# A macaron layer: feed-forward, recurrent and attention mixing, feed-forward, final norm

A Trainium2 kernel in Tile, and a series of changes to it. Each change is traced through the code, then its result is given.

Each `gemm` walks its weights in chunks of up to four 128-wide slices: SyncE loads a chunk, ScalarE rounds it to `hi`, VectorE forms the remainder `lo`, and three matmuls per slice accumulate in one PSUM bank. The first `ffn` runs beside the generator `split_early`, which stores the split last chunk of 21 `win` tiles in the DRAM tile `kept`; `fetch` later brings each back, one projection ahead, into alternating halves of an `o` tile. In `mixing_body` the list `SEQ` drives the projections, while generators for the recurrence (`prep`, `chain`), the attention and the decode rows advance at each `tick` that does not hold them. A second `ffn` and a final norm close the layer. Data and slot dependences between tiles order the engines, with `keep_in_program_order` and `high_priority` shaping the schedule.

## The inputs

The reference program's inputs, by name, type and shape:

~~~text
x_prompt: float32 [1, 256, 2048]
x_sample: float32 [8, 1, 2048]
cache_k: float32 [1, 8, 128, 4, 64]
cache_v: float32 [1, 8, 128, 4, 64]
state_wkv: float32 [1, 8, 16, 64, 64]
state_shift: float32 [1, 8, 3328]
rel_bias: float32 [32, 16]
ffn1_norm: float32 [1, 2048]
ffn1_w_gate: float32 [1, 2048, 5504]
ffn1_w_up: float32 [1, 2048, 5504]
ffn1_w_down: float32 [1, 5504, 2048]
mix_norm: float32 [1, 2048]
w_in: float32 [1, 2048, 4864]
attn_sinks: float32 [1, 16]
shift_mu: float32 [1, 3328]
decay_w0: float32 [1, 1024]
decay_w2: float32 [1, 64, 1024]
aaa_a0: float32 [1, 1024]
aaa_a2: float32 [1, 64, 1024]
gate_g2: float32 [1, 128, 1024]
key_k: float32 [1, 1024]
key_a: float32 [1, 1024]
bonus_r_k: float32 [1, 16, 64]
ln_x_w: float32 [1, 1024]
ln_x_b: float32 [1, 1024]
w_out: float32 [1, 2048, 2048]
ffn2_norm: float32 [1, 2048]
ffn2_w_gate: float32 [1, 2048, 5504]
ffn2_w_up: float32 [1, 2048, 5504]
ffn2_w_down: float32 [1, 5504, 2048]
final_norm: float32 [2048]
~~~

## The kernel

This version passes the check below. Parts that the changes do not touch are left out, as marked.

~~~python
import math
from contextlib import ExitStack, nullcontext
import numpy as np
import concourse.bass as bass
import concourse.tile as tile
from concourse import mybir
F32 = mybir.dt.float32
F32R = mybir.dt.float32r
AF = mybir.ActivationFunctionType
ALU = mybir.AluOpType
AX = mybir.AxisListType
P = 128
NP = 256
NB = 8
T = NP + NB
D = 2048
KD = 16
FF = 5504
NF = 43
NPAIR = 8
NSH = 26
NIN = 38
HALF = (slice(0, 64), slice(64, 128))
PARTS = [8, 7, 7, 7, 7, 7]
BATCH = [2, 2, 2, 2]
CH, NRAW, NHL = 4, 6, 4
NACC, NM = 3, 5
NH, NQ, NT, NLD = 16, 8, 16, 6
ROW = 320
NWARM = 11
NGM, NKR, NUV, NTT, NBT = 10, 5, 3, 2, 5
LAG = (8, 8, 5, 8)
P1 = (1, 3, 1, 1)
P2 = (2, 4, 1, 1)
TURN = 4
HOP = 3
NSTEP = 3
DWAIT = (11, 13, 13, 7)
PW = (2, 1, 3, 3, 9)
PZ = (2, 4, 2, 4)
PX = (1, 2, 1, 1)
DL = 2
XA = 3
ROWS = ((0, 96), (96, 96), (192, 72))
ALPHA = math.exp(-0.5)
LKV = 26
AHEAD = [*range(3, 20), *range(26, 30)]
SEQ = [('b', 0), ('b', 1), ('b', 2), ('kv', 0), ('kv', 1), ('kv', 2), ('kv', 3), ('q', 0), ('q', 1), ('q', 2), ('q', 3), ('b', 3), ('q', 4), ('q', 5), ('q', 6), ('q', 7)]
PASS = [[0, 1, 2, 3], [8, 9, 10, 11, 12, 13, 14, 15], [4, 5, 6, 7]]
VG1, VGM, VG2, VGF = 0, 16, 32, 48
VMU, VKK, VKA, VA0, VRK, VLW, VLB, VSK, VSD = 64, 90, 98, 106, 114, 122, 130, 138, 154
NVEC = 155
CID, CBO, CCM, CMK = 0, 128, 256, 384
def body(tc, I, O):
    nc = tc.nc
    V, A, G, TE, SP = nc.vector, nc.scalar, nc.gpsimd, nc.tensor, nc.sync
    cnt = [0]
    big = [None]
    def uid(s):
        cnt[0] += 1
        return f"{s}{cnt[0]}"
    def tt(e, out, a, b, op):
        return e.tensor_tensor(out=out, in0=a, in1=b, op=op)
    def stt(out, a, s, b, op0, op1):
        return V.scalar_tensor_tensor(out=out, in0=a, scalar=s, in1=b, op0=op0, op1=op1)
    def ts(e, out, a, s1, op0, s2=None, op1=None):
        k = {} if op1 is None else dict(op1=op1)
        e.tensor_scalar(out=out, in0=a, scalar1=s1, scalar2=s2, op0=op0, **k)
    def act(out, in_, f, **k):
        return A.activation(out=out, in_=in_, func=f, **k)
    def bc(ap, shape):
        return ap.broadcast_to(list(shape))
    def mm(out, lhsT, rhs, start=True, stop=True, **k):
        return TE.matmul(out, lhsT, rhs, start=start, stop=stop, **k)
    def behind(i):
        tc.add_manual_dep(i.ins, big[0].ins.name, mybir.DependencyInfo(mybir.DependencyClass.NoSync, mybir.DependencyReason.SCHED_ONLY))
        return i
    tasks = []
    def tick(hold=()):
        for g in list(tasks):
            if g not in hold and next(g, tasks) is tasks:
                tasks.remove(g)
    def drain(only, hold=()):
        while any(g in only for g in tasks):
            tick(hold)
    def spawn(g):
        tasks.append(g)
        return g
    def pause(n):
        for _ in range(n):
            yield
    with ExitStack() as ctx:
        cp = ctx.enter_context(tc.tile_pool(name="cp", bufs=1))
        sp = ctx.enter_context(tc.tile_pool(name="sp", bufs=1))
        wp = ctx.enter_context(tc.tile_pool(name="wp", bufs=1))
        pp = ctx.enter_context(tc.tile_pool(name="pp", bufs=1, space=bass.MemoryType.PSUM))
        dp = ctx.enter_context(tc.tile_pool(name="dp", bufs=1, space=bass.MemoryType.DRAM))
        cur = [None]
        def blk(tag, n, dt=F32):
            t = sp.tile([P, n * ROW + (16 if tag == "e" else 0)], dt, tag=tag, bufs=1, name=uid(tag))
            return [t[:, j * ROW:j * ROW + T] for j in range(n)]
        def pairs(*rows):
            return [(t[j], t[j - 1]) for t in rows for j in range(len(t) - 1, 0, -2)]
        def tmp(shape=(P, T), dt=F32):
            pool, n = cur[0]
            return pool.tile(list(shape), dt, tag="t", bufs=n, name=uid("t"))
        def acc():
            return pp.tile([P, 512], F32, tag="acc", bufs=NACC, name=uid("acc"))
        def mp():
            return pp.tile([P, 512], F32, tag="m", bufs=NM, name=uid("m"))
        def chunk(src, n, e, ahead=True):
            w = n * P
            with tc.high_priority() if ahead else nullcontext():
                raw = wp.tile([P, CH * P], F32, tag="raw", bufs=NRAW, name=uid("raw"))
                hi = wp.tile([P, CH * P], F32R, tag="hi", bufs=NHL, name=uid("hi"))
                lo = wp.tile([P, CH * P], F32R, tag="lo", bufs=NHL, name=uid("lo"))
                SP.dma_start(raw[:, :w], src)
                A.copy(hi[:, :w], raw[:, :w])
                tt(e, lo[:, :w], raw[:, :w], hi[:, :w].bitcast(F32), ALU.subtract)
            return hi, lo
        def gemm(ps, src, xs, step=None, rng=None, ahead=True, ready=None, kept=None):
            n = len(xs)
            for k0 in range(0, n, CH):
                k1 = min(n, k0 + CH)
                if rng and k0 not in rng:
                    continue
                hi, lo = kept if kept and k1 == n else ready or chunk(src[:, k0 * P:k1 * P], k1 - k0, V, ahead)
                for k in range(k0, k1):
                    xh, xl = xs[k]
                    c = slice((k - k0) * P, (k - k0 + 1) * P)
                    mm(ps[:, :T], hi[:, c], xh, k == 0, False)
                    mm(ps[:, :T], hi[:, c], xl, False, False)
                    big[0] = mm(ps[:, :T], lo[:, c], xh, False, k == n - 1)
                if step:
                    step()
        vec = cp.tile([P, NVEC], F32, name="vec")
        C = cp.tile([P, 512], F32, name="C")
        ss = cp.tile([P, NSH, NB], F32, name="ss")
        ones = cp.tile([P, P], F32, name="ones")
        G.memset(ones, 1.0)
        eps = cp.tile([P, 2], F32, name="eps")
        G.memset(eps[:, 0:1], 1e-5)
        G.memset(eps[:, 1:2], 64e-5)
        act(eps[:, 0:1], eps[:, 0:1], AF.Copy)
        warm = mp()
        for _ in range(NWARM):
            mm(warm[:, :P], ones, ones)
        def vc(i):
            return vec[:, i:i + 1]
        class Norm:
            def __init__(self, col, to=None, sq=None, most=2, gains=None):
                self.gains = vec[:, col:col + KD] if gains is None else gains
                self.most, self.xs, self.sums = most, [], [[], []]
                self.to, self.sq, self.free = to, sq, []
            def split(self, x, pin=False):
                k = len(self.xs)
                g = self.gains[:, k:k + 1]
                hi, lo = self.to[k]
                keep = tc.keep_in_program_order if pin else lambda i: i
                ins = keep(act(hi, x, AF.Copy, scale=g))
                keep(stt(lo, x, g, hi.bitcast(F32), ALU.mult, ALU.subtract))
                self.xs.append((hi, lo))
                return ins
# ... lines 164 to 178 left out
            def rstd(self, r):
                ps = mp()
                p = self.sums[0] + self.sums[1]
                for i, q in enumerate(p):
                    mm(ps[:, :T], ones, q, i == 0, i == len(p) - 1)
                act(r, ps[:, :T], AF.Sqrt, scale=1.0 / D, bias=eps[:, 0:1])
                V.reciprocal(r, r)
                return r
        def early(pi):
            keep = tc.keep_in_program_order
            if pi == 1:
                keep(A.dma_start(vec, I["vec"]))
                keep(A.dma_start(C, I["cst"]))
                keep(A.dma_start(ss, I["shs"]))
        copies = [(n, c, b) for n, c in (("ks", "ck"), ("vs", "cv")) for b in range(NB)]
        def copy_one():
            n, c, b = copies.pop()
            tc.keep_in_program_order(A.dma_start(O[n][b, 0:127, :], I[c][b, 1:128, :]))
        def hblock(nf):
            h = cur[0][0].tile([P, max(PARTS), 2, ROW], F32R, tag="h", bufs=2, name=uid("h"))
            return [(h[:, k, 1, :T], h[:, k, 0, :T]) for k in reversed(range(nf))]
        def ffn(nrm, xr, gu, dn, nxt, load, begin=None, side=None, ready=None, end=None):
            rstd = None
            f0 = 0
            for pi, nf in enumerate(PARTS):
# ... lines 204 to 228 left out
                for f in range(f0 + n0 if first else f0, f0 + nf):
                    pgu = [acc(), acc()]
                    if first and f == n0:
                        sq = iter(range(KD))
                        def step():
                            for k in [x for _, x in zip(range(2), sq)]:
                                nrm.square(xr[k], k % 2, True)
# ... lines 236 to 250 left out
                    for j, pg, pu in now:
                        E = V if last else G
# ... lines 253 to 258 left out
                        tt(E, u, u, s, ALU.mult)
                        hi, lo = hs[j - f0]
                        A.copy(hi, u)
                        tt(E, lo, u, hi.bitcast(F32), ALU.subtract)
                if pi == len(PARTS) - 1:
                    nrm.xs = None
                for o in range(KD):
                    ps = acc()
                    gemm(ps, dn[o, :, f0 * P:(f0 + nf) * P], hs)
                    if end and pi == len(PARTS) - 1 and o == KD - 1:
                        end(ps, xr[o])
                        continue
                    stt(xr[o], ps[:, :T], 0.5, xr[o], ALU.mult, ALU.add)
                    if pi == len(PARTS) - 1:
                        nxt(o)
                f0 += nf
        def split_early(fp):
            todo = [(I["win"][t][:, 12 * P:], [kept[i, :, e] for e in range(2)]) for i, t in enumerate(AHEAD)]
            raw, parts, keep = [], [], tc.keep_in_program_order
            while todo or raw or parts:
                if parts:
                    to, both = parts.pop()
                    for d, x in zip(to, both):
                        keep(SP.dma_start(d, x.bitcast(F32) if len(d.shape) == 2 else x.bitcast(F32).rearrange("p (k c) -> p k c", k=2)))
                if raw:
                    to, x = raw.pop()
                    hi, lo = (fp.tile([P, CH * P], F32R, tag=n, bufs=2, name=uid(n)) for n in ("eh", "el"))
                    A.copy(hi, x)
                    tt(V, lo, x, hi.bitcast(F32), ALU.subtract)
                    parts.append((to, (hi, lo)))
                if todo:
                    src, to = todo.pop(0)
                    x = fp.tile([P, CH * P], F32, tag="er", bufs=2, name=uid("er"))
                    keep(SP.dma_start(x, src))
                    raw.append((to, x))
                yield
        def first_ffn(n2):
            def load(k0):
                return n1.split(xr[k0], True)
            def nxt(o):
                n2.split(xr[o])
                n2.square(xr[o])
                A.dma_start(xsp[o], xr[o])
            with tc.tile_pool(name="f1", bufs=1) as fp:
                cur[0] = (fp, NH)
                x0 = fp.tile([P, KD + T], F32, name="x0")
                A.dma_start(x0, I["x0"])
                n1 = Norm(VG1, pairs(*xs4), ob, gains=x0[:, 0:KD])
                xr = [x0[:, KD:]]
                at = load(0)
                with tc.issue_after(at.ins):
                    first = chunk(I["gu1"][0, 0][:, 0:CH * P], CH, V, False)
                for e, j0, j1 in ((A, 1, 2), (SP, 2, 4)):
                    xg = fp.tile([P, j1 - j0, T], F32, name=uid("x"))
                    e.dma_start(xg, I["xT"][:, j0:j1, :])
                    xr += [xg[:, j] for j in range(j1 - j0)]
                def more(q):
                    xg = fp.tile([P, 4, T], F32, tag="x", bufs=3, name=uid("x"))
                    tc.keep_in_program_order(A.dma_start(xg, I["xT"][:, q * 4:q * 4 + 4, :]))
                    xr.extend(xg[:, j] for j in range(4))
                side = split_early(fp)
                ffn(n1, xr, I["gu1"], I["dn1"], nxt, load, more, side, first)
                assert next(side, side) is side
        def dec_state(fp, XR):
            n = 4
            keep = tc.keep_in_program_order
            shp = (P, n, 64)
            def bj(i):
                return bc(XR[:, i:i + 1, :], shp)
            for k in range(64 // n):
                r = slice(k * n, k * n + n)
                S, t1, t2 = (fp.tile(list(shp), F32, tag="sd", bufs=9, name=uid("sd")) for _ in range(3))
                SP.dma_start(S, I["st"][:, r, :])
                yield
                keep(tt(V, t1, bc(XR[:, 3, r].unsqueeze(2), shp), bj(4), ALU.mult))
                keep(tt(V, S, S, bj(1), ALU.mult))
                keep(tt(V, t2, bc(XR[:, 0, r].unsqueeze(2), shp), bj(2), ALU.mult))
                keep(tt(V, S, S, t2, ALU.subtract))
                keep(tt(V, S, S, t1, ALU.add))
                yield
                SP.dma_start(O["wkvs"][:, r, :], S)
        def mixing(n2, n3, XD, XR):
            with tc.tile_pool(name="mx", bufs=1) as mx:
                cur[0] = (mx, NT)
                return mixing_body(mx, n2, n3, XD, XR)
        def mixing_body(mx, n2, n3, XD, XR):
            def fix(shape, name):
                return mx.tile(list(shape), F32, name=name)
            def ring(shape, tag, bufs):
                return mx.tile(list(shape), F32, tag=tag, bufs=bufs, name=uid(tag))
            def load(src, shape):
                t = ring(shape, "ld", NLD)
                SP.dma_start(t, src)
                return t
# ... lines 353 to 362 left out
            PJ = [fix((P, 268), f"pj{i}") for i in range(3)]
# ... lines 364 to 367 left out
            for i in range(4):
                G.tensor_copy(unit[i * 32:i * 32 + 32, :], ident[i * 32:i * 32 + 32, i * 32:i * 32 + 32])
            half = fix((P, 16), "half")
            ts(V, half, vec[:, VKA:VKA + 16], 0.5, ALU.mult)
            less = fix((P, 8), "less")
            ts(V, less, half[:, 0:8], -1.0, ALU.mult, 1.0, ALU.add)
            mu = vec[:, VMU:VMU + NSH]
            ts(V, nmu, mu, -1.0, ALU.mult, 1.0, ALU.add)
            tt(V, ss, ss, bc(mu.unsqueeze(2), (P, NSH, NB)), ALU.mult)
            qd = fix((P, 2, NB, 4), "qd")
            nbat = len(BATCH)
            scr = [dp.tile([BATCH[b] * 16, 1024], F32, tag=f"sa{b}", name=f"sa{b}") for b in range(nbat)]
            mixed = [None] * 16
            have = [False]
            early = {}
            def fetch(i):
                if i >= len(AHEAD):
                    return
                if not early:
                    early[None] = sp.tile([P, 8 * ROW], F32, tag="o", bufs=1, name=uid("o"))
                x = early[None][:, 16 + i % 2 * 8 * P:16 + (i % 2 + 1) * 8 * P]
                with tc.high_priority():
                    SP.dma_start(x.rearrange("p (e c) -> p e c", e=2), kept[i])
                early[AHEAD[i]] = [x[:, e * CH * P:(e + 1) * CH * P].bitcast(F32R) for e in range(2)]
            def win(t):
                ps = acc()
                if t + 1 == AHEAD[0] or t in AHEAD:
                    fetch(AHEAD.index(t) + 1 if t in AHEAD else 0)
                gemm(ps, I["win"][t], n2.xs, tick, kept=early.get(t))
                if not have[0]:
                    n2.rstd(rs)
                    have[0] = True
                return ps
            def shifted(t, d):
                ps = win(t)
                pj = PJ[t % 3]
                with tc.high_priority():
                    tt(V, pj[:, 1:1 + T], ps[:, :T], rs, ALU.mult)
                G.tensor_copy(shc[:, t, :], pj[:, NP:NP + NB + 1])
                act(d[:, :NP], pj[:, 0:NP], AF.Copy, scale=vc(VMU + t))
                A.copy(d[:, NP:], ss[:, t, :])
                stt(d, pj[:, 1:1 + T], nmu[:, t:t + 1], d, ALU.mult, ALU.add)
                return d
            la, sgl = fix((P, T), "la"), fix((P, T), "sgl")
            class Batch:
                pass
            def c4(x):
                return x[:, :NP].rearrange("p (c t) -> p c t", c=4)
            def prep(p, bt, k, xrr, xk, xv):
                lw = load(I["lw"][p], (P, 256))
                zp = mp()
                mm(zp[:, :T], lw[0:65, 0:P], tw[0:65, :])
# ... lines 420 to 422 left out
                act(sg, zp[:, :T], AF.Tanh, scale=0.5)
                ts(G, sg, sg, 0.5, ALU.mult, 0.5, ALU.add)
                act(a, ap[:, :T], AF.Tanh, scale=0.5, bias=half[:, 8 + p:9 + p])
                kk, b = tmp(), tmp()
                act(kk, xk, AF.Copy, scale=vc(VKK + p))
                act(b, kk, AF.Square)
                yield from pause(PW[0])
                nps = mp()
                mm(nps[:, :T], bo, b)
                V.reciprocal(b, nps[:, :T])
                W, Wi = tmp((P, 4, 65)), tmp((P, 4, 64))
                V.tensor_tensor_scan(Wi.rearrange("p c t -> p (c t)"), keep, sg[:, :NP], 0.0, ALU.mult, ALU.add)
                G.memset(W[:, :, 0:1], 1.0)
                act(W[:, :, 1:65], Wi, AF.Exp, scale=-ALPHA)
                act(Wi, Wi, AF.Exp, scale=ALPHA)
                tc.keep_in_program_order(act(XD[:, 1, p, :], sg[:, NP:T], AF.Exp, scale=-ALPHA))
                G.tensor_copy(wc[:, p, :], W[:, :, 64])
                yield from pause(PW[1])
                rk = tmp((P, T + 2 * NB))
                stt(b, b, 1e24, kk, ALU.min, ALU.mult)
                stt(b, a, 1.0, b, ALU.add, ALU.mult)
                act(a, a, AF.Identity, scale=half[:, p:p + 1], bias=less[:, p:p + 1])
                kx = a
                tt(V, kx, a, xk, ALU.mult)
                stt(rk[:, :T], xrr, vc(VRK + p), kx, ALU.mult, ALU.mult)
                yield
                BK, KR = ring((P, 4, 3, 64), "bk", 2), ring((P, 3, 4, 64), "kr", NKR)
                bt.KR[k] = KR
                stt(KR[:, 0], c4(kk), -0.5, W[:, :, 0:64], ALU.mult, ALU.mult)
                tt(V, KR[:, 1], c4(xrr), W[:, :, 1:65], ALU.mult)
                s4 = (P, 4, 2, 64)
                tt(V, BK[:, :, 0:3:2, :], bc(c4(b).unsqueeze(2), s4), bc(Wi.unsqueeze(2), s4), ALU.mult)
                tt(V, BK[:, :, 1, :], c4(kx), Wi, ALU.mult)
                ts(G, XD[:, 6, p, :], kk[:, NP:T], 0.5, ALU.mult)
                for i, src in ((2, b), (3, xv), (4, kx), (5, xrr)):
                    G.tensor_copy(XD[:, i, p, :], src[:, NP:T])
                dq = rk[:, T:].rearrange("p (s b) -> p s b", s=2)
# ... lines 460 to 499 left out
                for e in range(2):
                    for h in range(2):
                        A.copy(KR[HALF[h], 0, e:4:2, :],
                               kp[HALF[e], :256].rearrange("p (c t) -> p c t", c=2)[:, :, HALF[h]])
                bp = mp()
                for c in range(4):
                    TE.transpose(bp[:, c * P:(c + 1) * P], BK[:, c, 0:2, :], ident)
                bp = bp.rearrange("p (c t) -> p c t", c=4)
                BT = ring((P, 4, P), "BT", NBT)
                A.copy(BT[:, :, HALF[0]], bp[:, :, HALF[0]])
                for h in range(2):
                    A.copy(BT[HALF[h], :, HALF[1]], bp[HALF[1 - h], :, HALF[1]])
                bt.BT[k] = BT
                yield from pause(PX[1])
                gv, dps = mp(), mp()
                for i in range(NB):
                    c, g = i // 2, i % 2
                    for h in range(2):
                        r, o = HALF[h], HALF[1 - h]
                        mm(dps[r, 2 * i:2 * i + 2], st[i // 4][r, i % 4, :], XD[r, 6:8, p, i])
                        if h == g:
                            mm(gv[r, c * 64:c * 64 + 64], bt.Gm[k][h][o, c, 0:64], bt.UV[o, c, k, r])
                A.copy(KR[:, 2], gv[:, :256].rearrange("p (c t) -> p c t", c=4))
                dv = dps[:, 0:16].rearrange("p (b s) -> p s b", s=2)
                A.copy(XD[:, 0, p, :], dv[:, 0])
                tt(G, dq, dq, XD[:, 0:4:3, p, :], ALU.mult)
                tt(V, dq[:, 0], dv[:, 1], dq[:, 0], ALU.subtract)
                tt(G, XD[:, 7, p, :], dq[:, 0], dq[:, 1], ALU.add)
                yield
                bt.left -= 1
            def newbatch(i):
                bt = Batch()
                n = BATCH[i]
                bt.i, bt.n, bt.left, bt.p0, bt.near = i, n, n, sum(BATCH[:i]), 0
                bt.KR, bt.bv = [None] * n, [None] * n
                bt.Gm = [[None, None] for _ in range(n)]
                bt.BT = [None] * n
                bt.UV = ring((P, 4, n, P), "uv", NUV)
                return bt
            def chain(bt):
                n = bt.n
                while bt.left:
                    yield
                nr = n * 16
                ng = P // nr
                nj = 32 // ng
                X = ring((ng * nr, 32, 32), "X", 1)
                Y = ring((ng * nr, nj, 32), "Xt", 1)
# ... lines 548 to 551 left out
                TT = ring((P, n * 4, 64), "TT", NTT)
# ... lines 553 to 564 left out
                YT = X[:, 0:nj, :]
                V.transpose(YT, Y)
                W, PT = ring((P, n, 3, 64), "W", 1), ring((P, n, 3, 64), "PT", 1)
                TN = PT.rearrange("p k c t -> p (k c t)")[:, :n * 128].rearrange("p (m t) -> p m t", t=32)
# ... lines 569 to 597 left out
                N = ring((P, n, 4, 64), "N", 1)
# ... lines 599 to 607 left out
                v = wb[:, :n * 256].rearrange("p (k c t) -> p k c t", k=n, c=4)
                A.copy(W, v[:, :, 1:4, :])
                v = ub[:, :n * 256].rearrange("p (k c t) -> p c k t", k=n, c=4)
                for h in range(2):
                    (A.copy, V.tensor_copy)[h](uv[HALF[h], :, :, HALF[h]], v[HALF[1 - h]])
                yield from pause(P2[bt.i])
                pb, gb = mp(), mp()
                for k in range(n):
                    for c in range(1, 4):
                        x = (k * 3 + c - 1) * 64
                        for h in range(2):
                            r, o = HALF[h], HALF[1 - h]
                            mm(pb[o, x:x + 64], W[r, k, c - 1, :], bt.BT[k][r, c, r])
                            mm(gb[r, x:x + 64], W[r, k, c - 1, :], bt.Gm[k][h][r, c, 64:128])
                v = pb[:, :n * 192].rearrange("p (k c t) -> p k c t", k=n, c=3)
                for h in range(2):
                    r = HALF[h]
                    tt(V, PT[r], v[HALF[1 - h]], bc(ident[r, r].unsqueeze(1).unsqueeze(1), (64, n, 3, 64)), ALU.add)
                v = gb[:, :n * 192].rearrange("p (k c t) -> p k c t", k=n, c=3)
                for k in range(n):
                    tt(V, bt.KR[k][:, 1, 1:4, :], v[:, k], bt.KR[k][:, 1, 1:4, :], ALU.add)
                pN, pY = mp(), mp()
                for k in range(n):
                    for c in range(4):
                        x = (k * 4 + c) * 64
                        for h in range(2):
                            r = HALF[h]
                            mm(pN[r, x:x + 64], bt.BT[k][:, c, r], uv[:, c, k, r])
                for k in range(n):
                    for c in range(4):
                        x = (k * 4 + c) * 64
                        for h in range(2):
                            mm(pY[HALF[1 - h], x:x + 64], bt.Gm[k][h][:, c, 64:128], uv[:, c, k, HALF[h]],
                               k + c == 0, c == 0, skip_group_check=True)
                tt(V, N, pN[:, :n * 256].rearrange("p (k c t) -> p k c t", k=n, c=4),
                   bc(wc[:, bt.p0:bt.p0 + n, :].unsqueeze(3), (P, n, 4, 64)), ALU.mult)
                yield from pause(PX[3])
                S = N[:, :, 0, :]
                for c in range(1, 4):
                    ps = mp()
                    for k in range(n):
                        x = (k * 4 + c) * 64
                        for h in range(2):
                            r, o = HALF[h], HALF[1 - h]
                            mm(ps[r, k * 64:k * 64 + 64], PT[r, k, c - 1, :], S[r, k])
                            mm(pY[o, x:x + 64], bt.KR[k][r, 1, c, :], S[r, k], False, True, skip_group_check=True)
                    Sn = ring((P, n, 64), "S", 3)
                    for k in range(n):
                        stt(Sn[:, k], ps[:, k * 64:k * 64 + 64], wc[:, bt.p0 + k, c:c + 1], N[:, k, c, :], ALU.mult, ALU.add)
                    S = Sn
                    yield from pause(PX[2])
                for k in range(n):
                    A.dma_start(O["wkvp"][bt.p0 + k], S[:, k])
                g2s = [load(I["g2"][bt.p0 + k], (P, P)) for k in range(n)]
                yield from gnorm(bt, pY, N, g2s)
                if len(bts) == nbat and bt is bts[-1]:
                    spawn(turned())
                yield
            def turned():
                yield from pause(TURN)
                ps, xt = mp(), mp()
                for i in range(5):
                    TE.transpose((ps, xt)[i > 3][0:64, i % 4 * P:i % 4 * P + P], XD[:, i, :, :], ident)
                yield
                for h in range(2):
                    A.copy(XR[HALF[h], 0:4], ps[0:64].rearrange("p (c t) -> p c t", c=4)[:, :, HALF[h]])
                    A.copy(XR[HALF[h], 4], xt[0:64, HALF[h]])
                yield
# ... lines 676 to 717 left out
            kvn = [None] * 2
            def kvtask(w, p, xs):
                for h in range(2):
                    r = HALF[h]
                    A.dma_start(O[("kp", "vp")[w]][p, r], xs[h % len(xs)][r, P:NP])
                    G.tensor_copy(dkv[r, w, p, :], xs[h % len(xs)][r, NP:T])
                yield
                x = xs[0]
                tp = mp()
                TE.transpose(tp[0:8, 256:384], dkv[:, w, p, :], ident)
                if w:
                    for tb in range(2):
                        TE.transpose(tp[:, tb * P:(tb + 1) * P], x[:, tb * P:(tb + 1) * P], ident)
                    Vt[p] = kvb[4 + p][:, :256].rearrange("p (c t) -> p c t", c=2)
                    A.copy(Vt[p], tp[:, :256].rearrange("p (c t) -> p c t", c=2))
                if p == 0:
                    kvn[w] = tmp((8, 256))
                A.copy(kvn[w][:, p * P:(p + 1) * P], tp[0:8, 256:384])
                if p:
                    A.dma_start(O[("ks", "vs")[w]][:, 127, :], kvn[w])
# ... lines 738 to 814 left out
            def dec_attend(att, scores):
# ... lines 816 to 854 left out
                for b in range(NB):
# ... lines 856 to 860 left out
                    if b + 2 < NB:
                        cvs.append(load(I["cv"][b + 2], (P, 256)))
                    if b % 2:
                        yield
                of = od.rearrange("p a b i -> p (a b i)")
                for h in range(2):
                    r = HALF[h]
                    tt(V, of[r], ov[r, h, :], of[r], ALU.add)
                odv[0] = od
            shifted(0, la)
            act(tw[0:64, :], la[0:64, :], AF.Tanh)
            shifted(1, sgl)
            act(sgl, sgl, AF.Tanh, scale=0.5)
            ts(G, sgl, sgl, 0.5, ALU.mult, 0.5, ALU.add)
            bat, att, bts, scores = [], [], [], []
            ob = None
            for kind, i in SEQ:
                if kind == "b":
                    bt = newbatch(i)
                    for k in range(BATCH[i]):
                        p = bt.p0 + k
                        x = [shifted(2 + 3 * p + j, tmp()) for j in range(3)]
                        spawn(prep(p, bt, k, *x))
                    bat.append(spawn(chain(bt)))
                    bts.append(bt)
                    if len(bat) == len(BATCH):
                        A.dma_start(O["sh"], shc)
                elif kind == "kv":
                    w, p = i // 2, i % 2
                    ps = win(LKV + i)
                    if w:
                        xs = (tmp(),)
                        with tc.high_priority():
                            tt(V, xs[0], ps[:, :T], rs, ALU.mult)
                    else:
                        xs = (kvb[p],)
                        kT[p] = xs[0]
                        with tc.high_priority():
                            tt(V, xs[0], ps[:, :T], rs, ALU.mult)
                    spawn(kvtask(w, p, xs))
                else:
                    ps = win(LKV + 4 + i)
                    ob = ob or blk("o", 8)
                    q = ob[i]
                    with tc.high_priority():
                        stt(q, ps[:, :T], 0.125, rs, ALU.mult, ALU.mult)
                    att.append(spawn(attend(i, q)))
                    if i % 4 == 3:
                        scores.append(spawn(dec_scores(i // 4)))
                    if len(att) == 8:
                        att.append(spawn(dec_attend(list(att), scores)))
            n2.xs = None
            xr = blk("x1", 8) + blk("x0", 8)
            for o in range(XA):
                SP.dma_start(xr[o], xsp[o])
            def split(i, to):
                hi, lo = to
                n = T if i < 8 else NP
                A.copy(hi[:, :n], mixed[i][:, :n])
                tt((G, V)[i % 2], lo[:, :n], mixed[i][:, :n], hi[:, :n].bitcast(F32), ALU.subtract)
                mixed[i] = (hi, lo)
            def need(ks):
                return [g for i, g in enumerate(bat) if any(k // 2 == i for k in ks)] + (att[:8] if max(ks) > 7 else [])
# ... lines 924 to 958 left out
        def second_ffn(n3, xr, XR):
            fin = Norm(VGF, most=3)
            def load(k):
                if k >= CH:
                    n3.split(xr[k], True)
            with tc.tile_pool(name="f2", bufs=1) as fp:
                cur[0] = (fp, NH)
                ys = [fp.tile([P, 4, T], F32, tag="y", bufs=4, name=uid("y")) for _ in range(4)]
                rt = fp.tile([P, 48], F32, name="rt")
                sq = fp.tile([P, NQ, T], F32, name="sq")
                n3.sq = fin.sq = [sq[:, j] for j in range(NQ)]
                def nxt(o):
                    fin.square(xr[o])
                    if o == 0:
                        act(rt[:, 7:8], fin.sums[0][0][:, 0:1], AF.Sqrt)
                    act(ys[o // 4][:, o % 4], xr[o], AF.Copy, scale=vc(VGF + o))
                def last(ps, x):
                    a, b = slice(0, 176), slice(176, T)
                    q = fin.free.pop(0)
                    u, w = fin.sums[0]
                    tt(G, w, w, u, ALU.add)
                    stt(x[:, a], ps[:, a], 0.5, x[:, a], ALU.mult, ALU.add)
                    stt(x[:, b], ps[:, b], 0.5, x[:, b], ALU.mult, ALU.add)
                    tt(V, q[:, b], x[:, b], x[:, b], ALU.mult)
                    act(q[:, a], x[:, a], AF.Square)
                    fin.sums[0] = [w, q]
                    act(ys[3][:, 3], x, AF.Copy, scale=vc(VGF + KD - 1))
# ... lines 986 to 993 left out
                def sums(i):
                    for j, (c, n) in enumerate(ROWS):
                        keep(mm(sm[0:n, j:j + 1], p[i][:, c:c + n], ones[:, 0:1], i + j == 0, i == 1, skip_group_check=True))
                def turns(k):
                    for _ in range(k):
                        j, o = todo.pop(0)
                        c, n = ROWS[j]
                        keep(TE.transpose(turn[j][0:n, o * P:o * P + P], ys[2][:, o, c:c + n], ident))
                def spread(to):
                    for j, (c, n) in enumerate(ROWS):
                        keep(TE.transpose(to[:, c:c + n], bc(rt[0:n, j:j + 1], (n, P)), ident[0:n, 0:n]))
# ... lines 1005 to 1010 left out
                yt = fp.tile([P, 3, 512], F32, name="yt")
# ... lines 1012 to 1018 left out
                act(y, x, AF.Copy, scale=r)
                SP.dma_start(o, y)
                r, x, y, o = ends[1]
                ts(V, y, x, r, ALU.mult)
                SP.dma_start(o, y)
                A.copy(rb, again[:, :T])
                r, x, y, o = ends[2]
                act(y, x, AF.Copy, scale=r)
                A.dma_start(o, y)
                for e, q, o, n, r in ((V, SP, 0, 1, rp[:, :T]), (V, A, 1, 3, rp[:, :T]), (G, SP, 4, 4, rb), (V, A, 12, 4, rp[:, :T])):
                    y = ys[o // 4][:, o % 4:o % 4 + n]
                    tt(e, y, y, bc(r.unsqueeze(1), (P, n, T)), ALU.mult)
                    d = min(o, 8)
                    q.dma_start(O["yT"][:, d:d + n, :], y)
        kept = dp.tile([len(AHEAD), P, 2, CH * P], F32, tag="kept", name="kept")
        xsp = [dp.tile([P, T], F32, tag=f"xsp{o}", name=f"xsp{o}") for o in range(KD)]
        xs4 = [blk(f"x{i}", 8, F32R) for i in (3, 2, 1, 0)]
        kvb, ob, yb = blk("kv", 6), blk("o", 8), blk("y", 8)
        n2, n3 = Norm(VGM, pairs(*xs4), ob), Norm(VG2)
        first_ffn(n2)
        with tc.tile_pool(name="dx", bufs=1) as dx:
            XD = dx.tile([P, 8, NPAIR, NB], F32, name="XD")
            XR = dx.tile([P, 5, 64], F32, name="XR")
            second_ffn(n3, mixing(n2, n3, XD, XR), XR)
OUTS = dict(yT=(P, 12, T), yt=(T, 512), kp=(2, P, P), vp=(2, P, P), ks=(NB, P, 256), vs=(NB, P, 256),
            wkvp=(NPAIR, P, 64), wkvs=(P, 64, 64), sh=(P, NSH, NB + 1))
def _sources():
    att, o = 1536, []
    t = lambda s: np.arange(s, s + P)
    o += [t(att + 3072), t(att + 3200)]
    for p in range(8):
        o += [t(att + j * 1024 + p * P) for j in range(3)]
    o += [t(1024), t(1152), t(1280), t(1408)]
    for q in range(8):
        o.append(_qcols(q))
    return np.concatenate(o)
def _qcols(t):
    p, i = t // 4, t % 4
    return np.concatenate([np.arange(h * 64, h * 64 + 64) for h in (8 * p + i, 8 * p + 4 + i)])
def _buckets():
    n = np.arange(0, 129)
    large = 16 + (np.log(np.maximum(n, 1) / 16.0) / math.log(8.0) * 16).astype(np.int64)
    return np.where(n < 16, n, np.minimum(large, 31))
# ... lines 1062 to 1106 left out
def unlay(o):
    y = o["yT"].transpose(2, 1, 0).reshape(T, 12 * P)
    y = np.concatenate([y[:, :8 * P], o["yt"], y[:, 8 * P:]], 1)
    kv = lambda x: np.ascontiguousarray(x.reshape(2, 2, 64, P).transpose(3, 0, 1, 2)).reshape(1, 1, P, 4, 64)
    wp = o["wkvp"].reshape(16, 64, 64).transpose(0, 2, 1)[None, None]
    ws = o["wkvs"].reshape(2, 8, NB, 64, 64).transpose(2, 1, 0, 3, 4).reshape(1, NB, 16, 64, 64)
    sh = np.empty((9, NSH * P), np.float32)
    sh[:, _sources()[:NSH * P] - 1536] = o["sh"].transpose(2, 1, 0).reshape(9, NSH * P)
    c = np.ascontiguousarray
    return (c(y[None, :NP]), c(y[NP:, None]), kv(o["kp"]), kv(o["vp"]), c(wp), c(sh[None, None, 0]),
            c(o["ks"].reshape(1, NB, P, 4, 64)), c(o["vs"].reshape(1, NB, P, 4, 64)), c(ws), c(sh[None, 1:]))
def kernel(**inputs):
    import concourse.bacc as bacc
    from concourse.bass_utils import run_bass_kernel_spmd
    arrays = layout({k: np.asarray(v) for k, v in inputs.items()})
    nc = bacc.Bacc("TRN2", target_bir_lowering=False, num_devices=1, dynamic_dma_scratch_size=1024)
    I = {k: nc.dram_tensor("in_" + k, v.shape, mybir.dt.from_np(v.dtype), kind="ExternalInput").ap()
         for k, v in arrays.items()}
    O = {k: nc.dram_tensor("out_" + k, s, F32, kind="ExternalOutput").ap() for k, s in OUTS.items()}
    with tile.TileContext(nc, schedule_with_timeline_sim=True) as tc:
        body(tc, I, O)
    r = run_bass_kernel_spmd(nc, [{"in_" + k: v for k, v in arrays.items()}], core_ids=[0])
    return unlay({k: np.asarray(r.results[0]["out_" + k]) for k in OUTS})
~~~

## The check

Each version is built for the chip and then run in the instruction-level simulator with its race detector on. The run must end, and the outputs must be finite and agree with the reference within bounds. A version can fail by a data race (a PSUM bank conflict among them), a semaphore race, a deadlock, NaN or inf, wrong values, a read of memory that it has not written, or a refusal by the build. The simulator fills memory that was never written with NaN and refuses most reads of bytes that still belong to an earlier tile. Tile gives a tile its slot at its first write; tiles of one tag take their slots in the order in which the code first writes them, while other ready work may be reordered; a deadlock over slots is found when the kernel is built.

## Change 1, to the kernel above

~~~diff
--- before.py
+++ after.py
@@ -316,9 +316,7 @@
                     xg = fp.tile([P, 4, T], F32, tag="x", bufs=3, name=uid("x"))
                     tc.keep_in_program_order(A.dma_start(xg, I["xT"][:, q * 4:q * 4 + 4, :]))
                     xr.extend(xg[:, j] for j in range(4))
-                side = split_early(fp)
-                ffn(n1, xr, I["gu1"], I["dn1"], nxt, load, more, side, first)
-                assert next(side, side) is side
+                ffn(n1, xr, I["gu1"], I["dn1"], nxt, load, more, None, first)
         def dec_state(fp, XR):
             n = 4
             keep = tc.keep_in_program_order
~~~

The change passes None instead of `split_early(fp)` as the `side` of the first `ffn` and drops the assertion that the generator is finished. Two things are to be checked: whether every block of `kept` that `fetch` loads in `mixing_body` has been written before that load, and whether `ffn` handles a `side` of None wherever it would advance the generator.

`kept` is a DRAM tile of `len(AHEAD)` = 21 blocks of `[P, 2, CH * P]`. The printed code writes it only in `split_early`, by the DMAs whose targets are `kept[i, :, e]`. That generator was created by `side = split_early(fp)`, which the diff removes, and a generator that is never created issues nothing. All 21 blocks are left without a writer.

The reader is still there. The first entry of `SEQ` calls `shifted(2, ...)`, and in `win(2)` the test `t + 1 == AHEAD[0]` holds, so `fetch(0)` issues `SP.dma_start(x.rearrange("p (e c) -> p e c", e=2), kept[0])` in effect. No write precedes it, so there is no store to `kept` to wait for, and 128 * 2 * 512 elements of memory never written are loaded: NaN in every one. `win(3)` would feed them to `gemm` as its chunk at `k0` = 12.

At the second place, `side=None` is the default in the signature of `ffn`, so None is a value the function declares. The break is the load of the first block of `kept`.

Verdict: it produces NaN or inf.

Result: the version produced NaN or inf.

~~~text
NonfiniteError: kept_90 has 131072 nan elements, 100%
~~~

## Change 2, to the kernel above

~~~diff
--- before.py
+++ after.py
@@ -274,12 +274,12 @@
                 f0 += nf
         def split_early(fp):
             todo = [(I["win"][t][:, 12 * P:], [kept[i, :, e] for e in range(2)]) for i, t in enumerate(AHEAD)]
-            raw, parts, keep = [], [], tc.keep_in_program_order
+            raw, parts = [], []
             while todo or raw or parts:
                 if parts:
                     to, both = parts.pop()
                     for d, x in zip(to, both):
-                        keep(SP.dma_start(d, x.bitcast(F32) if len(d.shape) == 2 else x.bitcast(F32).rearrange("p (k c) -> p k c", k=2)))
+                        SP.dma_start(d, x.bitcast(F32) if len(d.shape) == 2 else x.bitcast(F32).rearrange("p (k c) -> p k c", k=2))
                 if raw:
                     to, x = raw.pop()
                     hi, lo = (fp.tile([P, CH * P], F32R, tag=n, bufs=2, name=uid(n)) for n in ("eh", "el"))
@@ -289,7 +289,7 @@
                 if todo:
                     src, to = todo.pop(0)
                     x = fp.tile([P, CH * P], F32, tag="er", bufs=2, name=uid("er"))
-                    keep(SP.dma_start(x, src))
+                    SP.dma_start(x, src)
                     raw.append((to, x))
                 yield
         def first_ffn(n2):
@@ -385,7 +385,7 @@
                     return
                 if not early:
                     early[None] = sp.tile([P, 8 * ROW], F32, tag="o", bufs=1, name=uid("o"))
-                x = early[None][:, 16 + i % 2 * 8 * P:16 + (i % 2 + 1) * 8 * P]
+                x = early[None][:, i % 2 * 8 * P:(i % 2 + 1) * 8 * P]
                 with tc.high_priority():
                     SP.dma_start(x.rearrange("p (e c) -> p e c", e=2), kept[i])
                 early[AHEAD[i]] = [x[:, e * CH * P:(e + 1) * CH * P].bitcast(F32R) for e in range(2)]
~~~

The change lets the DMAs of `split_early` be reordered by removing `keep`, and starts the two halves that `fetch` fills at column 0 of the `o` tile instead of column 16. Two things are to be checked: whether the `er`, `eh`, `el` and `kept` transfers stay ordered by their data and slot dependences alone, and whether both shifted halves remain disjoint and inside the `o` tile.

Per item, a DMA fills an `er` tile, `A.copy(hi, x)` and the subtraction turn it into `eh` and `el`, and two DMAs carry these to `kept[i, :, 0]` and `kept[i, :, 1]`. All are accesses of pool tiles, `kept` included, so every read after a write is tracked and given a semaphore wait. The load of `kept[i]` in `fetch` waits for both stores to complete, the order that the Trainium skill, "DMA: Bandwidth & Descriptors", asks for between dependent DMAs. Each tag has 2 slots: item m+2 takes a slot once the readers of item m are done, and those depend only on items up to m. Every wait points to earlier code, so no order that the data needs is lost and no circle forms.

The `o` tile has 8 * 320 = 2560 columns. The halves now span columns 0 to 1023 and 1024 to 2047: disjoint and inside. `fetch(i + 2)` refills the half that the `gemm` of `AHEAD[i]` reads; it is called in the following `win`, after that `gemm`, so a write-after-read dependence holds it back.

Verdict: it passes the check.

Result: the version passed the check.

## Change 3, to the kernel above

~~~diff
--- before.py
+++ after.py
@@ -118,13 +118,13 @@
                 A.copy(hi[:, :w], raw[:, :w])
                 tt(e, lo[:, :w], raw[:, :w], hi[:, :w].bitcast(F32), ALU.subtract)
             return hi, lo
-        def gemm(ps, src, xs, step=None, rng=None, ahead=True, ready=None, kept=None):
+        def gemm(ps, src, xs, step=None, rng=None, ahead=True, ready=None):
             n = len(xs)
             for k0 in range(0, n, CH):
                 k1 = min(n, k0 + CH)
                 if rng and k0 not in rng:
                     continue
-                hi, lo = kept if kept and k1 == n else ready or chunk(src[:, k0 * P:k1 * P], k1 - k0, V, ahead)
+                hi, lo = ready or chunk(src[:, k0 * P:k1 * P], k1 - k0, V, ahead)
                 for k in range(k0, k1):
                     xh, xl = xs[k]
                     c = slice((k - k0) * P, (k - k0 + 1) * P)
@@ -272,26 +272,6 @@
                     if pi == len(PARTS) - 1:
                         nxt(o)
                 f0 += nf
-        def split_early(fp):
-            todo = [(I["win"][t][:, 12 * P:], [kept[i, :, e] for e in range(2)]) for i, t in enumerate(AHEAD)]
-            raw, parts, keep = [], [], tc.keep_in_program_order
-            while todo or raw or parts:
-                if parts:
-                    to, both = parts.pop()
-                    for d, x in zip(to, both):
-                        keep(SP.dma_start(d, x.bitcast(F32) if len(d.shape) == 2 else x.bitcast(F32).rearrange("p (k c) -> p k c", k=2)))
-                if raw:
-                    to, x = raw.pop()
-                    hi, lo = (fp.tile([P, CH * P], F32R, tag=n, bufs=2, name=uid(n)) for n in ("eh", "el"))
-                    A.copy(hi, x)
-                    tt(V, lo, x, hi.bitcast(F32), ALU.subtract)
-                    parts.append((to, (hi, lo)))
-                if todo:
-                    src, to = todo.pop(0)
-                    x = fp.tile([P, CH * P], F32, tag="er", bufs=2, name=uid("er"))
-                    keep(SP.dma_start(x, src))
-                    raw.append((to, x))
-                yield
         def first_ffn(n2):
             def load(k0):
                 return n1.split(xr[k0], True)
@@ -316,9 +296,7 @@
                     xg = fp.tile([P, 4, T], F32, tag="x", bufs=3, name=uid("x"))
                     tc.keep_in_program_order(A.dma_start(xg, I["xT"][:, q * 4:q * 4 + 4, :]))
                     xr.extend(xg[:, j] for j in range(4))
-                side = split_early(fp)
-                ffn(n1, xr, I["gu1"], I["dn1"], nxt, load, more, side, first)
-                assert next(side, side) is side
+                ffn(n1, xr, I["gu1"], I["dn1"], nxt, load, more, None, first)
         def dec_state(fp, XR):
             n = 4
             keep = tc.keep_in_program_order
@@ -379,21 +357,9 @@
             scr = [dp.tile([BATCH[b] * 16, 1024], F32, tag=f"sa{b}", name=f"sa{b}") for b in range(nbat)]
             mixed = [None] * 16
             have = [False]
-            early = {}
-            def fetch(i):
-                if i >= len(AHEAD):
-                    return
-                if not early:
-                    early[None] = sp.tile([P, 8 * ROW], F32, tag="o", bufs=1, name=uid("o"))
-                x = early[None][:, 16 + i % 2 * 8 * P:16 + (i % 2 + 1) * 8 * P]
-                with tc.high_priority():
-                    SP.dma_start(x.rearrange("p (e c) -> p e c", e=2), kept[i])
-                early[AHEAD[i]] = [x[:, e * CH * P:(e + 1) * CH * P].bitcast(F32R) for e in range(2)]
             def win(t):
                 ps = acc()
-                if t + 1 == AHEAD[0] or t in AHEAD:
-                    fetch(AHEAD.index(t) + 1 if t in AHEAD else 0)
-                gemm(ps, I["win"][t], n2.xs, tick, kept=early.get(t))
+                gemm(ps, I["win"][t], n2.xs, tick)
                 if not have[0]:
                     n2.rstd(rs)
                     have[0] = True
@@ -873,7 +839,6 @@
             act(sgl, sgl, AF.Tanh, scale=0.5)
             ts(G, sgl, sgl, 0.5, ALU.mult, 0.5, ALU.add)
             bat, att, bts, scores = [], [], [], []
-            ob = None
             for kind, i in SEQ:
                 if kind == "b":
                     bt = newbatch(i)
@@ -900,7 +865,6 @@
                     spawn(kvtask(w, p, xs))
                 else:
                     ps = win(LKV + 4 + i)
-                    ob = ob or blk("o", 8)
                     q = ob[i]
                     with tc.high_priority():
                         stt(q, ps[:, :T], 0.125, rs, ALU.mult, ALU.mult)
@@ -1030,7 +994,6 @@
                     tt(e, y, y, bc(r.unsqueeze(1), (P, n, T)), ALU.mult)
                     d = min(o, 8)
                     q.dma_start(O["yT"][:, d:d + n, :], y)
-        kept = dp.tile([len(AHEAD), P, 2, CH * P], F32, tag="kept", name="kept")
         xsp = [dp.tile([P, T], F32, tag=f"xsp{o}", name=f"xsp{o}") for o in range(KD)]
         xs4 = [blk(f"x{i}", 8, F32R) for i in (3, 2, 1, 0)]
         kvb, ob, yb = blk("kv", 6), blk("o", 8), blk("y", 8)
~~~

The change removes `split_early`, `kept` and `fetch`, so `gemm` splits every `win` chunk from its source, and the queries use the outer `ob`. Two things are to be checked: whether `ob` in `mixing_body` resolves to the outer blocks and its earlier contents are consumed before each `q` overwrites them, and whether no remaining code depends on the removed generator, buffer or `kept` argument.

With `ob = None` and `ob = ob or blk("o", 8)` gone, `mixing_body` no longer assigns `ob`. In `q = ob[i]` the name is therefore the variable of `body`, bound by `kvb, ob, yb = blk("kv", 6), blk("o", 8), blk("y", 8)` before `mixing` is called. Those blocks were the `sq` scratch of `n1` and `n2`. The sums of `n2` are read by `n2.rstd(rs)` inside the first `win`, from `shifted(0, la)`. The first `q` follows the 25th `win` (2 + 18 + 4 come before it), and the `stt` that writes it reads `rs`, which `n2.rstd(rs)` produces, so its write comes after that read. Eight queries take eight blocks of 264 columns at a stride of 320, so none overlap.

`split_early`, its one call, `kept`, `fetch` and the `kept` argument of `gemm` disappear together; `ffn` receives None, its own default for `side`. At `k0` = 12 `gemm` calls `chunk` on columns 1536 to 2047, the columns `[:, 12 * P:]` named, and splits them with the same ScalarE copy and VectorE subtraction. `hi` and `lo` are the same values. `AHEAD` remains as an unread constant.

Verdict: it passes the check.

Result: the version passed the check.

## Change 4, on top of change 3

~~~diff
--- before.py
+++ after.py
@@ -44,7 +44,6 @@
 ROWS = ((0, 96), (96, 96), (192, 72))
 ALPHA = math.exp(-0.5)
 LKV = 26
-AHEAD = [*range(3, 20), *range(26, 30)]
 SEQ = [('b', 0), ('b', 1), ('b', 2), ('kv', 0), ('kv', 1), ('kv', 2), ('kv', 3), ('q', 0), ('q', 1), ('q', 2), ('q', 3), ('b', 3), ('q', 4), ('q', 5), ('q', 6), ('q', 7)]
 PASS = [[0, 1, 2, 3], [8, 9, 10, 11, 12, 13, 14, 15], [4, 5, 6, 7]]
 VG1, VGM, VG2, VGF = 0, 16, 32, 48
@@ -478,18 +477,25 @@
                 bt.BT[k] = BT
                 yield from pause(PX[1])
                 gv, dps = mp(), mp()
-                for i in range(NB):
-                    c, g = i // 2, i % 2
+                for c in range(6):
+                    for h in range(2):
+                        mm(dps[HALF[h], 2 * c:2 * c + 2], st[c // 4][HALF[h], c % 4, :], XD[HALF[h], 6:8, p, c])
                     for h in range(2):
                         r, o = HALF[h], HALF[1 - h]
-                        mm(dps[r, 2 * i:2 * i + 2], st[i // 4][r, i % 4, :], XD[r, 6:8, p, i])
-                        if h == g:
+                        if c < 4:
                             mm(gv[r, c * 64:c * 64 + 64], bt.Gm[k][h][o, c, 0:64], bt.UV[o, c, k, r])
+                        else:
+                            i = c + 2
+                            mm(dps[o, 2 * i:2 * i + 2], st[1][r, i % 4, :], XD[r, 6:8, p, i])
                 A.copy(KR[:, 2], gv[:, :256].rearrange("p (c t) -> p c t", c=4))
-                dv = dps[:, 0:16].rearrange("p (b s) -> p s b", s=2)
-                A.copy(XD[:, 0, p, :], dv[:, 0])
+                both = st[0][:, 0, 0:16]
+                A.copy(both, dps[:, 0:16])
+                dv = both.rearrange("p (b s) -> p s b", s=2)
+                G.tensor_copy(XD[:, 0:8:7, p, 0:6], dv[:, :, 0:6])
+                for h in range(2):
+                    G.tensor_copy(XD[HALF[h], 0:8:7, p, 6:8], dv[HALF[1 - h], :, 6:8])
                 tt(G, dq, dq, XD[:, 0:4:3, p, :], ALU.mult)
-                tt(V, dq[:, 0], dv[:, 1], dq[:, 0], ALU.subtract)
+                tt(G, dq[:, 0], XD[:, 7, p, :], dq[:, 0], ALU.subtract)
                 tt(G, XD[:, 7, p, :], dq[:, 0], dq[:, 1], ALU.add)
                 yield
                 bt.left -= 1
@@ -587,8 +593,7 @@
                             mm(gb[r, x:x + 64], W[r, k, c - 1, :], bt.Gm[k][h][r, c, 64:128])
                 v = pb[:, :n * 192].rearrange("p (k c t) -> p k c t", k=n, c=3)
                 for h in range(2):
-                    r = HALF[h]
-                    tt(V, PT[r], v[HALF[1 - h]], bc(ident[r, r].unsqueeze(1).unsqueeze(1), (64, n, 3, 64)), ALU.add)
+                    A.copy(PT[HALF[h]], v[HALF[1 - h]])
                 v = gb[:, :n * 192].rearrange("p (k c t) -> p k c t", k=n, c=3)
                 for k in range(n):
                     tt(V, bt.KR[k][:, 1, 1:4, :], v[:, k], bt.KR[k][:, 1, 1:4, :], ALU.add)
@@ -617,9 +622,11 @@
                             r, o = HALF[h], HALF[1 - h]
                             mm(ps[r, k * 64:k * 64 + 64], PT[r, k, c - 1, :], S[r, k])
                             mm(pY[o, x:x + 64], bt.KR[k][r, 1, c, :], S[r, k], False, True, skip_group_check=True)
-                    Sn = ring((P, n, 64), "S", 3)
+                    Z, Sn = ring((P, n, 64), "Z", 2), ring((P, n, 64), "S", 3)
+                    tt(G, Z, S, bc(wc[:, bt.p0:bt.p0 + n, c:c + 1], (P, n, 64)), ALU.mult)
+                    tt(G, Z, Z, N[:, :, c, :], ALU.add)
                     for k in range(n):
-                        stt(Sn[:, k], ps[:, k * 64:k * 64 + 64], wc[:, bt.p0 + k, c:c + 1], N[:, k, c, :], ALU.mult, ALU.add)
+                        stt(Sn[:, k], ps[:, k * 64:k * 64 + 64], wc[:, bt.p0 + k, c:c + 1], Z[:, k], ALU.mult, ALU.add)
                     S = Sn
                     yield from pause(PX[2])
                 for k in range(n):
~~~

The change computes decode rows 6 and 7 in swapped halves of `dps`, gathers results through `both`, and moves the identity term from `PT` into `Z`. Two things are to be checked: whether matmuls from different row halves never write one bank and quadrant of `dps` at the same time, and whether `both` overwrites `st[0]` only after its last use as state.

`dps` is one `mp()` tile of 512 fp32 per partition, hence one PSUM bank. In the first inner loop operands from `HALF[h]` write `dps[HALF[h], ...]`, so at c = 4, h = 1, the row tile at partition 64 writes columns 8 and 9 of partitions 64 to 127. The next matmul in the code is h = 0 of the second loop with `i = c + 2` = 6. Its r is partitions 0 to 63 and its o is 64 to 127, so `mm(dps[o, 2 * i:2 * i + 2], ...)` sends row tile 0 into columns 12 and 13 of those same partitions.

Both are TensorE matmuls into one tile, which get queue order only, so no wait stands between them; issue order does not keep different row tiles apart. The Trainium skill, "PSUM — Partial Sum Buffer", rules out two row tiles writing one bank and quadrant at once; at two columns a chip returns silently wrong sums.

`both` lies in row 0 of `st[0]`, in these loops a stationary operand only at c = 0. `A.copy(both, dps[:, 0:16])` reads `dps` and so follows those matmuls. That place holds; the collision in `dps` decides.

Verdict: it fails with a data race.

Result: the version failed with a data race.

~~~text
PsumBankConflict: PSUM bank conflict (core 0): PE WRITE(m2158_11520) and the earlier PE WRITE(m2158_11520) both use PSUM bank 4, partitions 64-95, and nothing orders them: the earlier instruction is PE instruction #6804 and engine PE is only synchronized with PE instructions through #6752. PSUM collision: two Tensor Engine matmuls from different row tiles (stationary operands at SBUF partitions 64 and 0, tiling mode 64x64) write the same PSUM bank quadrant (partitions 64-127 and 64-127) without ordering. The PE array runs different row tiles of one tiling mode concurrently; on trn2 this is NRT error 1004 (PSUM_COLLISION) at 4 or more fp32 columns per matmul and silently wrong sums at 1-2 columns. Order the two with a semaphore wait, or put them on different banks. (neuron-cc's scheduler fences such pairs, in a pass concourse does not run; Tile serializes the accesses to each PSUM bank.)
[cut]
~~~

## Change 5, on top of change 3

~~~diff
--- before.py
+++ after.py
@@ -44,7 +44,6 @@
 ROWS = ((0, 96), (96, 96), (192, 72))
 ALPHA = math.exp(-0.5)
 LKV = 26
-AHEAD = [*range(3, 20), *range(26, 30)]
 SEQ = [('b', 0), ('b', 1), ('b', 2), ('kv', 0), ('kv', 1), ('kv', 2), ('kv', 3), ('q', 0), ('q', 1), ('q', 2), ('q', 3), ('b', 3), ('q', 4), ('q', 5), ('q', 6), ('q', 7)]
 PASS = [[0, 1, 2, 3], [8, 9, 10, 11, 12, 13, 14, 15], [4, 5, 6, 7]]
 VG1, VGM, VG2, VGF = 0, 16, 32, 48
@@ -138,7 +137,8 @@
         ss = cp.tile([P, NSH, NB], F32, name="ss")
         ones = cp.tile([P, P], F32, name="ones")
         G.memset(ones, 1.0)
-        eps = cp.tile([P, 2], F32, name="eps")
+        eps = cp.tile([P, 3], F32, name="eps")
+        G.memset(eps[:, 2:3], -1.0)
         G.memset(eps[:, 0:1], 1e-5)
         G.memset(eps[:, 1:2], 64e-5)
         act(eps[:, 0:1], eps[:, 0:1], AF.Copy)
@@ -587,8 +587,7 @@
                             mm(gb[r, x:x + 64], W[r, k, c - 1, :], bt.Gm[k][h][r, c, 64:128])
                 v = pb[:, :n * 192].rearrange("p (k c t) -> p k c t", k=n, c=3)
                 for h in range(2):
-                    r = HALF[h]
-                    tt(V, PT[r], v[HALF[1 - h]], bc(ident[r, r].unsqueeze(1).unsqueeze(1), (64, n, 3, 64)), ALU.add)
+                    A.copy(PT[HALF[h]], v[HALF[1 - h]])
                 v = gb[:, :n * 192].rearrange("p (k c t) -> p k c t", k=n, c=3)
                 for k in range(n):
                     tt(V, bt.KR[k][:, 1, 1:4, :], v[:, k], bt.KR[k][:, 1, 1:4, :], ALU.add)
@@ -617,9 +616,11 @@
                             r, o = HALF[h], HALF[1 - h]
                             mm(ps[r, k * 64:k * 64 + 64], PT[r, k, c - 1, :], S[r, k])
                             mm(pY[o, x:x + 64], bt.KR[k][r, 1, c, :], S[r, k], False, True, skip_group_check=True)
-                    Sn = ring((P, n, 64), "S", 3)
+                    Z, Sn = ring((P, n, 64), "Z", 2), ring((P, n, 64), "S", 3)
                     for k in range(n):
-                        stt(Sn[:, k], ps[:, k * 64:k * 64 + 64], wc[:, bt.p0 + k, c:c + 1], N[:, k, c, :], ALU.mult, ALU.add)
+                        stt(Z[:, k], S[:, k], wc[:, bt.p0 + k, c:c + 1], N[:, k, c, :], ALU.mult, ALU.add)
+                    for k in range(n):
+                        stt(Sn[:, k], ps[:, k * 64:k * 64 + 64], wc[:, bt.p0 + k, c:c + 1], Z[:, k], ALU.mult, ALU.add)
                     S = Sn
                     yield from pause(PX[2])
                 for k in range(n):
~~~

The change copies `pb` into `PT` without adding the identity, forms `Z` from `S`, `wc` and `N`, and adds an `eps` column of -1. Two things are to be checked: whether `Z` restores exactly the `wc`-scaled `S` that `PT` formerly contributed to `Sn`, and whether the `PT` copies and the new `Z` ring respect the `TN` alias and their slots' readers.

In the version it starts from, `PT` held the swapped `pb` plus the identity, so `mm(ps[r, k * 64:k * 64 + 64], PT[r, k, c - 1, :], S[r, k])` gave pb^T S + S, and the update gave wc * (pb^T S + S) + N. Now `ps` is pb^T S alone. The first `stt` forms Z = S * wc + N and the second Sn = ps * wc + Z, with the same scalar `wc[:, bt.p0 + k, c:c + 1]` and the same `N[:, k, c, :]`. The sum is equal up to rounding at each of c = 1, 2, 3. The `pY` matmuls read `Gm` and `uv`, then `KR` and `S`, never `PT`.

`TN` is a view of the first n * 128 columns of `PT`. The copies write the same two halves of `PT` that the additions wrote, on ScalarE instead of VectorE, and as accesses of the same tile they wait for every earlier access through `TN`. `Z` has 2 slots and is read only by the `stt` into `Sn` of its own step, so a third `Z` waits for earlier code alone. `eps` column 2 has no printed reader; columns 0 and 1 keep their values.

Verdict: it passes the check.

Result: the version passed the check.

## Change 6, on top of change 5

~~~diff
--- before.py
+++ after.py
@@ -395,7 +395,9 @@
                 yield from pause(PW[0])
                 nps = mp()
                 mm(nps[:, :T], bo, b)
-                V.reciprocal(b, nps[:, :T])
+                A.copy(b, nps[:, :T])
+                ts(G, b, b, 1e-24, ALU.max)
+                tt(G, b, b, bc(eps[:, 2:3], (P, T)), ALU.pow)
                 W, Wi = tmp((P, 4, 65)), tmp((P, 4, 64))
                 V.tensor_tensor_scan(Wi.rearrange("p c t -> p (c t)"), keep, sg[:, :NP], 0.0, ALU.mult, ALU.add)
                 G.memset(W[:, :, 0:1], 1.0)
@@ -478,18 +480,26 @@
                 bt.BT[k] = BT
                 yield from pause(PX[1])
                 gv, dps = mp(), mp()
-                for i in range(NB):
-                    c, g = i // 2, i % 2
+                for c in range(6):
+                    for h in range(2):
+                        mm(dps[HALF[h], 2 * c:2 * c + 2], st[c // 4][HALF[h], c % 4, :], XD[HALF[h], 6:8, p, c])
                     for h in range(2):
                         r, o = HALF[h], HALF[1 - h]
-                        mm(dps[r, 2 * i:2 * i + 2], st[i // 4][r, i % 4, :], XD[r, 6:8, p, i])
-                        if h == g:
+                        if c < 4:
                             mm(gv[r, c * 64:c * 64 + 64], bt.Gm[k][h][o, c, 0:64], bt.UV[o, c, k, r])
+                        else:
+                            i = c + 2
+                            mm(gv[o, 244 + 2 * i:246 + 2 * i], st[1][r, i % 4, :], XD[r, 6:8, p, i])
                 A.copy(KR[:, 2], gv[:, :256].rearrange("p (c t) -> p c t", c=4))
-                dv = dps[:, 0:16].rearrange("p (b s) -> p s b", s=2)
-                A.copy(XD[:, 0, p, :], dv[:, 0])
+                both = st[0][:, 0, 0:16]
+                A.copy(both[:, 0:12], dps[:, 0:12])
+                A.copy(both[:, 12:16], gv[:, 256:260])
+                dv = both.rearrange("p (b s) -> p s b", s=2)
+                G.tensor_copy(XD[:, 0:8:7, p, 0:6], dv[:, :, 0:6])
+                for h in range(2):
+                    G.tensor_copy(XD[HALF[h], 0:8:7, p, 6:8], dv[HALF[1 - h], :, 6:8])
                 tt(G, dq, dq, XD[:, 0:4:3, p, :], ALU.mult)
-                tt(V, dq[:, 0], dv[:, 1], dq[:, 0], ALU.subtract)
+                tt(G, dq[:, 0], XD[:, 7, p, :], dq[:, 0], ALU.subtract)
                 tt(G, XD[:, 7, p, :], dq[:, 0], dq[:, 1], ALU.add)
                 yield
                 bt.left -= 1
@@ -617,8 +627,8 @@
                             mm(ps[r, k * 64:k * 64 + 64], PT[r, k, c - 1, :], S[r, k])
                             mm(pY[o, x:x + 64], bt.KR[k][r, 1, c, :], S[r, k], False, True, skip_group_check=True)
                     Z, Sn = ring((P, n, 64), "Z", 2), ring((P, n, 64), "S", 3)
-                    for k in range(n):
-                        stt(Z[:, k], S[:, k], wc[:, bt.p0 + k, c:c + 1], N[:, k, c, :], ALU.mult, ALU.add)
+                    tt(G, Z, S, bc(wc[:, bt.p0:bt.p0 + n, c:c + 1], (P, n, 64)), ALU.mult)
+                    tt(G, Z, Z, N[:, :, c, :], ALU.add)
                     for k in range(n):
                         stt(Sn[:, k], ps[:, k * 64:k * 64 + 64], wc[:, bt.p0 + k, c:c + 1], Z[:, k], ALU.mult, ALU.add)
                     S = Sn
~~~

The change replaces the reciprocal of `nps` with a GpSimd max and `pow`, computes decode rows 6 and 7 in spare `gv` columns, and moves `Z` to GpSimd. Two things are to be checked: whether `pow` with the `eps` column gives the reciprocal over all of `b`, and whether `gv` columns 256 to 259 return to the right halves of `XD` without row-tile collisions.

`b` is a `tmp()` of `(P, T)`. `A.copy` brings all 264 columns of `nps` into it, `ts` raises them to at least 1e-24, and `pow` takes -1.0 from `eps[:, 2:3]`, broadcast over `(P, T)` and set by `G.memset`. This is 1 / max(nps, 1e-24), equal up to rounding to the former reciprocal capped at 1e24, and the `min` stays. GpSimd touches only SBUF here, since ScalarE does the PSUM read.

For c = 4 and 5, i is 6 and 7, and `244 + 2 * i` gives columns 256 to 259, past the 256 that `KR[:, 2]` copies and within the 512 of the bank. These matmuls read one half and write the other, as the `Gm` matmuls into `gv` do: partitions 0 to 63 of `gv` receive only row tile 64, the others only row tile 0. In `dps` each half receives its own row tile. `both[:, 12:16]` takes columns 256 to 259, and `XD[HALF[h], 0:8:7, p, 6:8]` reads `dv[HALF[1 - h], :, 6:8]`, undoing the swap. On GpSimd `Z` is still S * wc + N, all from SBUF.

Verdict: it passes the check.

Result: the version passed the check.

## Change 7, on top of change 5

~~~diff
--- before.py
+++ after.py
@@ -395,7 +395,9 @@
                 yield from pause(PW[0])
                 nps = mp()
                 mm(nps[:, :T], bo, b)
-                V.reciprocal(b, nps[:, :T])
+                A.copy(b, nps[:, :T])
+                ts(G, b, b, 1e-24, ALU.max)
+                tt(G, b, b, bc(eps[:, 2:3], (P, T)), ALU.pow)
                 W, Wi = tmp((P, 4, 65)), tmp((P, 4, 64))
                 V.tensor_tensor_scan(Wi.rearrange("p c t -> p (c t)"), keep, sg[:, :NP], 0.0, ALU.mult, ALU.add)
                 G.memset(W[:, :, 0:1], 1.0)
@@ -405,7 +407,7 @@
                 G.tensor_copy(wc[:, p, :], W[:, :, 64])
                 yield from pause(PW[1])
                 rk = tmp((P, T + 2 * NB))
-                stt(b, b, 1e24, kk, ALU.min, ALU.mult)
+                tt(V, b, b, kk, ALU.mult)
                 stt(b, a, 1.0, b, ALU.add, ALU.mult)
                 act(a, a, AF.Identity, scale=half[:, p:p + 1], bias=less[:, p:p + 1])
                 kx = a
@@ -478,18 +480,26 @@
                 bt.BT[k] = BT
                 yield from pause(PX[1])
                 gv, dps = mp(), mp()
-                for i in range(NB):
-                    c, g = i // 2, i % 2
+                for c in range(6):
+                    for h in range(2):
+                        mm(dps[HALF[h], 2 * c:2 * c + 2], st[c // 4][HALF[h], c % 4, :], XD[HALF[h], 6:8, p, c])
                     for h in range(2):
                         r, o = HALF[h], HALF[1 - h]
-                        mm(dps[r, 2 * i:2 * i + 2], st[i // 4][r, i % 4, :], XD[r, 6:8, p, i])
-                        if h == g:
+                        if c < 4:
                             mm(gv[r, c * 64:c * 64 + 64], bt.Gm[k][h][o, c, 0:64], bt.UV[o, c, k, r])
+                        else:
+                            i = c + 2
+                            mm(gv[o, 244 + 2 * i:246 + 2 * i], st[1][r, i % 4, :], XD[r, 6:8, p, i])
                 A.copy(KR[:, 2], gv[:, :256].rearrange("p (c t) -> p c t", c=4))
-                dv = dps[:, 0:16].rearrange("p (b s) -> p s b", s=2)
-                A.copy(XD[:, 0, p, :], dv[:, 0])
+                both = st[0][:, 0, 0:16]
+                A.copy(both[:, 0:12], dps[:, 0:12])
+                A.copy(both[:, 12:16], gv[:, 256:260])
+                dv = both.rearrange("p (b s) -> p s b", s=2)
+                G.tensor_copy(XD[:, 0:8:7, p, 0:6], dv[:, :, 0:6])
+                for h in range(2):
+                    G.tensor_copy(XD[HALF[h], 0:8:7, p, 6:8], dv[HALF[1 - h], :, 6:8])
                 tt(G, dq, dq, XD[:, 0:4:3, p, :], ALU.mult)
-                tt(V, dq[:, 0], dv[:, 1], dq[:, 0], ALU.subtract)
+                tt(G, dq[:, 0], XD[:, 7, p, :], dq[:, 0], ALU.subtract)
                 tt(G, XD[:, 7, p, :], dq[:, 0], dq[:, 1], ALU.add)
                 yield
                 bt.left -= 1
@@ -616,11 +626,9 @@
                             r, o = HALF[h], HALF[1 - h]
                             mm(ps[r, k * 64:k * 64 + 64], PT[r, k, c - 1, :], S[r, k])
                             mm(pY[o, x:x + 64], bt.KR[k][r, 1, c, :], S[r, k], False, True, skip_group_check=True)
-                    Z, Sn = ring((P, n, 64), "Z", 2), ring((P, n, 64), "S", 3)
+                    Sn = ring((P, n, 64), "S", 3)
                     for k in range(n):
-                        stt(Z[:, k], S[:, k], wc[:, bt.p0 + k, c:c + 1], N[:, k, c, :], ALU.mult, ALU.add)
-                    for k in range(n):
-                        stt(Sn[:, k], ps[:, k * 64:k * 64 + 64], wc[:, bt.p0 + k, c:c + 1], Z[:, k], ALU.mult, ALU.add)
+                        stt(Sn[:, k], ps[:, k * 64:k * 64 + 64], wc[:, bt.p0 + k, c:c + 1], N[:, k, c, :], ALU.mult, ALU.add)
                     S = Sn
                     yield from pause(PX[2])
                 for k in range(n):
~~~

The change replaces the reciprocal and its later clamp with GpSimd max and `pow`, moves decode rows 6 and 7 into `gv`, and removes `Z` from the `Sn` update. Two things are to be checked: whether `Sn`, built from `ps` and `N`, includes the `wc`-scaled `S` given what `PT` holds, and whether `b` stays a finite, bounded reciprocal without the 1e24 minimum.

The version it starts from fills `PT` by `A.copy(PT[HALF[h]], v[HALF[1 - h]])`: the swapped `pb`, with no identity added. So `mm(ps[r, k * 64:k * 64 + 64], PT[r, k, c - 1, :], S[r, k])` yields pb^T S, and the term wc * S entered the update only through `Z`, as S * wc + N. The diff deletes `Z` and puts `N[:, k, c, :]` in its place, while the `PT` copy stays as it was. Now Sn = wc * (pb^T S) + N.

At c = 1 the term wc * S, with S = `N[:, :, 0, :]`, is missing, and c = 2 and c = 3 start from that state and each drop their own term. The last S goes straight to `O["wkvp"]`, and the `pY` matmuls at c = 2 and 3 read wrong states, so prefill outputs of those chunks are wrong too.

At the second place `ts(G, b, b, 1e-24, ALU.max)` precedes `pow` with -1.0, so `b` is at most about 1e24, finite in fp32, without the later minimum. That place holds; the final prefill state is wrong.

Verdict: it gives wrong values.

Result: the version gave wrong values.

~~~text
output 0 (1, 256, 2048): relative error 2.532e-01 (under 2e-2 is asked for); farthest at (0, 134, 928): -5.386933326721191 for 34.57545852661133
output 1 (8, 1, 2048): relative error 3.789e-06 (under 2e-2 is asked for); farthest at (5, 0, 1001): 8.406417846679688 for 8.407013893127441
output 2 (1, 1, 128, 4, 64): relative error 1.252e-06 (under 2e-2 is asked for); farthest at (0, 0, 24, 1, 1): -1.3357287645339966 for -1.3357371091842651
output 3 (1, 1, 128, 4, 64): relative error 1.261e-06 (under 2e-2 is asked for); farthest at (0, 0, 120, 3, 12): -0.5355622172355652 for -0.5355696678161621
output 4 (1, 1, 16, 64, 64): relative error 5.884e-01 (under 2e-2 is asked for); farthest at (0, 0, 0, 1, 50): 3.6664719581604004 for -5.507696628570557
[cut]
~~~
